# A change to a kernel

A Trainium2 kernel in Tile. Each change is traced through the code before it is run; then its result is given, and at the end why.

## The inputs

From the reference program:

~~~python
D_MODEL = 1024
BATCH = 1
SEQ = 1024
DEPTH = 2
DEC_BATCH = 8
DEC_SEQ = 16
PAST_LEN = 256
CHUNK = 64
HEAD_DIM = 64
N_HEADS_A = 8
BAND_CHUNKS = 8
BAND_PAST = BAND_CHUNKS * CHUNK
MAX_REL = 128
N_HEADS_B = 4
WIDTH_A = N_HEADS_A * HEAD_DIM
WIDTH_B = N_HEADS_B * 2 * HEAD_DIM
ATTN_IN = 3 * WIDTH_A + 3 * WIDTH_B
ATTN_OUT = WIDTH_A + WIDTH_B
CONV_WIDTH = 3
D_FF = -(-8 * D_MODEL // (3 * 256)) * 256
ROPE_THETA = 10000.0
EPS = 1e-6
Q_BLOCK = 128
NEG = -1e30
N_ATTN_LAYERS = (DEPTH + 1) // 2
N_CONV_LAYERS = DEPTH // 2
kernel_name = "chunk_stream_hybrid_band_diff_conv"
_drawn_inputs = setup_inputs
def setup_inputs(seed: int = 0) -> dict:
    key = jax.random.key(seed)
    ks = jax.random.split(key, 32)
    f = jnp.float32
    a_past = min(BAND_PAST, PAST_LEN)
    nrm = lambda k, shape, scale: jax.random.normal(k, shape, f) * scale
    return {
        'x_prompt': nrm(ks[0], (BATCH, SEQ, D_MODEL), 1.0),
        'x_sample': nrm(ks[1], (DEC_BATCH, DEC_SEQ, D_MODEL), 1.0),
        'cache_a_k': nrm(ks[2], (N_ATTN_LAYERS, DEC_BATCH, a_past, N_HEADS_A, HEAD_DIM), 1.0),
        'cache_a_v': nrm(ks[3], (N_ATTN_LAYERS, DEC_BATCH, a_past, N_HEADS_A, HEAD_DIM), 1.0),
        'cache_b_k': nrm(ks[4], (N_ATTN_LAYERS, DEC_BATCH, PAST_LEN, N_HEADS_B, 2, HEAD_DIM), 1.0),
        'cache_b_v': nrm(ks[5], (N_ATTN_LAYERS, DEC_BATCH, PAST_LEN, N_HEADS_B, 2 * HEAD_DIM), 1.0),
        'state_conv': nrm(ks[6], (N_CONV_LAYERS, DEC_BATCH, CONV_WIDTH - 1, D_MODEL), 1.0),
        'norm_mix': 1.0 + nrm(ks[7], (DEPTH, D_MODEL), 0.02),
        'norm_ffn': 1.0 + nrm(ks[8], (DEPTH, D_MODEL), 0.02),
        'norm_final': 1.0 + nrm(ks[9], (D_MODEL,), 0.02),
        'w_attn_in': nrm(ks[10], (N_ATTN_LAYERS, D_MODEL, ATTN_IN), D_MODEL ** -0.5),
        'w_attn_out': nrm(ks[11], (N_ATTN_LAYERS, ATTN_OUT, D_MODEL), ATTN_OUT ** -0.5),
        'rel_bias': nrm(ks[12], (N_ATTN_LAYERS, N_HEADS_A, 2 * MAX_REL + 1), 0.1),
        'lambda_q1': nrm(ks[13], (N_ATTN_LAYERS, HEAD_DIM), 0.1),
        'lambda_k1': nrm(ks[14], (N_ATTN_LAYERS, HEAD_DIM), 0.1),
        'lambda_q2': nrm(ks[15], (N_ATTN_LAYERS, HEAD_DIM), 0.1),
        'lambda_k2': nrm(ks[16], (N_ATTN_LAYERS, HEAD_DIM), 0.1),
        'subln_g': 1.0 + nrm(ks[17], (N_ATTN_LAYERS, 2 * HEAD_DIM), 0.02),
        'w_conv_in': nrm(ks[18], (N_CONV_LAYERS, D_MODEL, 3 * D_MODEL), D_MODEL ** -0.5),
        'conv_w': nrm(ks[19], (N_CONV_LAYERS, CONV_WIDTH, D_MODEL), CONV_WIDTH ** -0.5),
        'w_conv_out': nrm(ks[20], (N_CONV_LAYERS, D_MODEL, D_MODEL), D_MODEL ** -0.5),
        'w_ffn_gate': nrm(ks[21], (DEPTH, D_MODEL, D_FF), D_MODEL ** -0.5),
        'w_ffn_up': nrm(ks[22], (DEPTH, D_MODEL, D_FF), D_MODEL ** -0.5),
        'w_ffn_down': nrm(ks[23], (DEPTH, D_FF, D_MODEL), D_FF ** -0.5),
    }
def setup_inputs(seed=0):
    import zlib
    import numpy as np
    out = dict(_drawn_inputs(seed))
    spreads = {}
    factors = {'norm_ffn': 2.728, 'norm_final': 2.846, 'rel_bias': 7.019, 'subln_g': 3.652}
    for name, (base, spread) in spreads.items():
        noise = np.random.default_rng([zlib.crc32(name.encode()), seed]).standard_normal(out[name].shape)
        drawn = base * np.exp(spread * noise) if base else spread * noise
        out[name] = __import__('jax').numpy.asarray(drawn.astype(out[name].dtype))
    for name, factor in factors.items():
        out[name] = (out[name] * factor).astype(out[name].dtype)
    return out
~~~

## The kernel

This version passes the check below. Parts that the changes do not touch are left out, as marked.

~~~python
import heapq
import math
from contextlib import ExitStack
import numpy as np
import concourse.bass as bass
import concourse.tile as tile
from concourse import mybir
from concourse.masks import make_identity
F32 = mybir.dt.float32
F32R = mybir.dt.float32r
I32 = mybir.dt.int32
AF = mybir.ActivationFunctionType
ALU = mybir.AluOpType
DRAM = bass.MemoryType.DRAM
PSUM = bass.MemoryType.PSUM
P = 128
D = 1024
SEQ = 1024
DB, DS = 8, 16
NS = DB * DS
T = SEQ + NS
NB = 3
BLK = T // NB
KT = D // P
FF = 2816
FT = FF // P
PAST = 256
HD = 64
NHA, NHB = 8, 4
EPS = 1e-6
NEG = -1e30
LAM_INIT = 0.8 - 0.6 * math.exp(-0.0)
NY = 8
CHUNK = 4
PACE = 4.25
LAG = 8
TURN = 6
RBUFS = {"st": 6, "k": 2, "q": 2, "v": 4, "pT": 2, "ot": 2, "kc": 1, "vc": 1, "se": 3, "os": 2, "ks": 1, "qbd": 2, "vn": 1,
         "smask": 1, "bmask": 1, "rb": 3}
GBUFS = ({"bias": 2, "sb": 1, "e": 9}, {"tab": 2, "e": 5})
class Loom:
    def __init__(self):
        self.now, self.n, self.heap = 0, 0, []
    def spawn(self, gen, wait=0):
        self.n += 1
        heapq.heappush(self.heap, (self.now + wait, self.n, gen))
    def step(self):
        self.now += 1
        while self.heap and self.heap[0][0] <= self.now:
            at, n, gen = heapq.heappop(self.heap)
            wait = next(gen, None)
            if wait is not None:
                heapq.heappush(self.heap, (at + wait, n, gen))
    def drain(self):
        while self.heap:
            self.step()
class Banks:
    def __init__(self, tc, name, bufs):
        self.tc, self.name, self.bufs = tc, name, bufs
    def __enter__(self):
        self.stack = ExitStack().__enter__()
        self.pools = {t: self.stack.enter_context(self.tc.tile_pool(name=f"{self.name}{t}", bufs=n, space=PSUM, reuse_waits="tile")) for t, n in self.bufs.items()}
        return self
    def __exit__(self, *a):
        return self.stack.__exit__(*a)
    def tile(self, shape, dt, tag, name):
        return self.pools[tag].tile(shape, dt, tag=tag, name=name)
class K:
    def __init__(self, ctx, tc, i, o):
        self.tc, self.nc, self.i, self.o = tc, tc.nc, i, o
        self.ctx = ctx
        pool = lambda name, bufs, **kw: ctx.enter_context(tc.tile_pool(name=name, bufs=bufs, **kw))
        self.cp = pool("const", 1)
        self.tp = pool("tmp", 2)
        self.dp = pool("scratch", 1, space=DRAM)
        self.n = 0
        self.late = []
    def slot(self, name, shape=(P, T), dt=F32):
        self.n += 1
        return self.yp.tile(list(shape), dt, tag="y", name=f"{name}_{self.n}", bufs=NY)
    def tmp(self, name, shape, dt=F32, bufs=2):
        self.n += 1
        return self.tp.tile(list(shape), dt, tag=name, name=f"{name}_{self.n}", bufs=bufs)
    def get(self, tag, name, shape, dt=F32):
        self.n += 1
        pool, bufs = (self.rp, RBUFS[tag]) if tag in RBUFS else (self.gp, self.gbufs[tag])
        return pool.tile(list(shape), dt, tag=tag, name=f"{name}_{self.n}", bufs=bufs)
    def stage(self, name, dt=F32):
        return self.get("rb" if name == "rb" else "st", name, (P, BLK), dt)
    def early(self, name, dt=F32):
        return self.get({"sq": "ot", "ssq": "se", "diag": "pT", "rb": "rb"}[name], name, (P, BLK), dt)
    def small(self, name, dt=F32):
        self.n += 1
        return self.bp.tile([P, BLK], dt, tag=name, name=f"{name}_{self.n}", bufs=4 if name == "rb" else 2)
    def psum(self, pp, tag, shape=(P, BLK)):
        self.n += 1
        return pp.tile(list(shape), F32, tag=tag, name=f"ps_{tag}_{self.n}")
    def consts(self):
        nc, i, cp = self.nc, self.i, self.cp
        self.ident = cp.tile([P, P], F32, name="ident")
        make_identity(nc, self.ident)
        self.ones = cp.tile([P, P], F32, name="ones")
        nc.vector.memset(self.ones, 1.0)
        self.onesr = cp.tile([P, P], F32R, name="onesr")
        nc.vector.tensor_copy(self.onesr, self.ones)
        self.g = cp.tile([P, 5, KT], F32, name="gains")
        nc.sync.dma_start(self.g, i["gains"])
    def weights(self, src):
        nc = self.nc
        self.n += 1
        n = self.n
        raw = self.wp.tile([P, 8, P], F32, tag="wr", name=f"wr_{n}", bufs=2)
        nc.sync.dma_start(raw, src)
        hi = self.wp.tile([P, 8, P], F32R, tag="wh", name=f"wh_{n}", bufs=self.wbufs)
        lo = self.wp.tile([P, 8, P], F32R, tag="wl", name=f"wl_{n}", bufs=self.wbufs)
        nc.scalar.copy(hi, raw)
        nc.vector.tensor_tensor(lo, raw, hi.bitcast(F32), ALU.subtract)
        return hi, lo
    def mm3(self, ps, pairs, step=None):
        nc = self.nc
        n = len(pairs)
        for j, (wh, wl, xh, xl) in enumerate(pairs):
            nc.tensor.matmul(ps, wh, xh, start=(j == 0), stop=False)
            nc.tensor.matmul(ps, wh, xl, start=False, stop=False)
            nc.tensor.matmul(ps, wl, xh, start=False, stop=(j == n - 1))
            if step is not None:
                step()
        for late in self.late:
            late[0] -= 1
        due = [late for late in self.late if late[0] <= 0]
        self.late = [late for late in self.late if late[0] > 0]
        for late in due:
            late[1]()
    def product(self, ps, w, h, c, step=None):
        self.mm3(ps, [(w[0][:, k, :], w[1][:, k, :], h[k][0][:, c], h[k][1][:, c]) for k in range(KT)], step)
    def begin_norm(self, gi, htile, pp, tag, tmp=None, early=False):
        return {"gi": gi, "h": [None] * KT, "rb": [None] * NB, "acc": [None] * NB, "new": htile, "pp": pp, "tag": tag, "tmp": tmp or self.small, "early": early}
    def norm_tile(self, st, m, b, xb):
        nc = self.nc
        c = slice(b * BLK, (b + 1) * BLK)
        if st["new"] is not None:
            if st["h"][m] is None:
                st["h"][m] = (st["new"]("hh"), st["new"]("hl"))
            hi, lo = st["h"][m]
            gs = self.g[:, st["gi"], m:m + 1]
            if st["early"] and m % 2:
                nc.gpsimd.tensor_scalar(hi[:, c], xb, gs, 1.0, ALU.mult, ALU.mult)
            else:
                nc.scalar.activation(hi[:, c], xb, AF.Copy, scale=gs)
            nc.vector.scalar_tensor_tensor(lo[:, c], xb, gs, hi[:, c].bitcast(F32), ALU.mult, ALU.subtract)
        if not st["early"]:
            self.norm_sum(st, m, b, xb)
    def norm_sum(self, st, m, b, xb):
        nc = self.nc
        tp = st["tmp"]
        sq = tp("sq")
        nc.scalar.activation(sq, xb, AF.Square)
        if st["acc"][b] is None:
            st["acc"][b] = sq
        else:
            acc = tp("ssq")
            eng = nc.vector if (st["early"] and m % 3) or (st["new"] is None and m % 2) else nc.gpsimd
            eng.tensor_tensor(acc, st["acc"][b], sq, ALU.add)
            st["acc"][b] = acc
        if m == KT - 1:
            if st["early"]:
                self.norm_end(st, b)()
            elif b < NB - 1:
                self.late.append([3, lambda: self.late.append([5, self.norm_end(st, b)])])
            elif st["new"] is not None:
                self.late.append([1, lambda: self.late.append([2, self.norm_end(st, b)])])
            else:
                while self.late:
                    self.late.pop(0)[1]()
                self.norm_end(st, b)()
    def norm_end(self, st, b):
        tp = st["tmp"]
        ps = self.sums(st["pp"], st["tag"], st["acc"][b])
        r = self.rstd(ps[:, :3], D, *[self.tmp(t, (P, 3)) for t in "vty"])
        dg = self.diagonals(r, tp)
        def rest():
            q = self.spread(st["pp"], st["tag"], dg)
            rb = st["rb"][b] = tp("rb")
            self.nc.scalar.copy(rb, q)
            if "then" in st:
                st["then"](b, q, rb)
        return rest
    def sums(self, pp, tag, sq):
        ps = self.psum(pp, tag)
        for j in range(3):
            self.nc.tensor.matmul(ps[:, j:j + 1], sq[:, j * P:(j + 1) * P], self.ones[:, 0:1], start=True, stop=True)
        return ps
    def rstd(self, sums, width, v, t, y):
        ve = self.nc.vector
        ve.tensor_scalar(v, sums, 1.0 / width, EPS, ALU.mult, ALU.add)
        ve.tensor_scalar(t.bitcast(I32), v.bitcast(I32), 1, None, ALU.logical_shift_right)
        ve.tensor_scalar(y.bitcast(I32), t.bitcast(I32), -1.0, float(0x5F3759DF), ALU.mult, ALU.add)
        for _ in range(3):
            ve.scalar_tensor_tensor(t, y, -0.5, y, ALU.mult, ALU.mult)
            ve.tensor_tensor(t, t, v, ALU.mult)
            ve.scalar_tensor_tensor(y, t, 1.5, y, ALU.add, ALU.mult)
        return y
    def diagonals(self, r, tp):
# ... lines 204 to 208 left out
        for p in range(2):
            dg = tp("diag", F32R)
            for j in range(3):
                c, by = slice(j * P, (j + 1) * P), parts[:, p, j:j + 1].bitcast(F32)
                if p == 0:
                    nc.scalar.activation(dg[:, c], self.ident, AF.Copy, scale=by)
                else:
                    nc.gpsimd.tensor_scalar(dg[:, c], self.ident, by, 1.0, ALU.mult, ALU.mult)
            out.append(dg)
        return out
    def spread(self, pp, tag, dg):
        ps = self.psum(pp, tag)
        for p in range(2):
            self.nc.tensor.matmul(ps, self.onesr, dg[p], start=(p == 0), stop=(p == 1))
        return ps
    def accumulate(self, pp, x, y, wsrc, last=None, step=None, banks="g"):
        nc = self.nc
        nk = len(y)
        per = 8 // nk
        cut = [slice(b * BLK, (b + 1) * BLK) for b in range(NB)]
        def one(w, m, b):
            mm = m % per
            ps = self.psum(pp, banks[(m * NB + b) % len(banks)], (P, 512))[:, :BLK]
            self.mm3(ps, [(w[0][:, mm * nk + k, :], w[1][:, mm * nk + k, :], y[k][0][:, cut[b]], y[k][1][:, cut[b]]) for k in range(nk)], step)
            nc.vector.tensor_tensor(x[m][:, cut[b]], ps, x[m][:, cut[b]], ALU.add)
        if last is None:
            for mg in range(KT // per):
                w = self.weights(wsrc[mg])
                for m in range(mg * per, (mg + 1) * per):
                    for b in range(NB):
                        one(w, m, b)
        else:
            w = [self.weights(wsrc[mg]) for mg in range(KT // per)]
            for b in range(NB):
                for m in range(KT):
                    one(w[m // per], m, b)
                    last(m, b)
    def split(self, src):
        nc = self.nc
        hi = self.slot("sh", dt=F32R)
        lo = self.slot("sl", dt=F32R)
        nc.scalar.copy(hi, src)
        nc.vector.tensor_tensor(lo, src, hi.bitcast(F32), ALU.subtract)
        return hi, lo
    def lam(self):
        nc, i, cp = self.nc, self.i, self.cp
        lt = self.get("st", "lamin", (P, 4, HD))
        src = i["lam"]
        nc.sync.dma_start(lt, bass.AP(src.tensor, src.offset, [[0, P], [HD, 4], [1, HD]]))
        sm = cp.tile([P, 2], F32, name="lamsm")
        for j in range(2):
# ... lines 260 to 262 left out
        lam = cp.tile([P, 1], F32, name="lam")
# ... lines 264 to 266 left out
        pm = cp.tile([P, 2], F32, name="pm")
        nc.sync.dma_start(pm, i["parity"])
        lc = cp.tile([P, 1], F32, name="lamc")
        nc.vector.tensor_scalar(lc, pm[:, 1:2], lam, pm[:, 0:1], ALU.mult, ALU.add)
        self.lamc = lc
        sg = cp.tile([P, 1], F32, name="sublg")
        nc.sync.dma_start(sg, i["subln"])
        gs = cp.tile([P, 1], F32, name="subls")
        nc.vector.tensor_scalar(gs, sg, 1.0 - LAM_INIT, None, ALU.mult)
        self.gsub = gs
    def tables(self, rb):
        nc, i = self.nc, self.i
        t = [self.get("tab", nm, (P, T)) for nm in ("cos", "sin")]
        self.rot = []
        for b in range(NB):
            c = slice(b * BLK, (b + 1) * BLK)
            for z, nm in zip(t, ("cos", "sin")):
                nc.sync.dma_start(z[:, c], i[nm][:, c])
            nc.vector.tensor_tensor(t[0][:, c], t[0][:, c], rb[b], ALU.mult)
            nc.gpsimd.tensor_tensor(t[1][:, c], t[1][:, c], rb[b], ALU.mult)
            self.rot.append((t[0][:, c], t[1][:, c]))
    def project(self, pp, st, g, ft, loom, order, w, banks=""):
        nc, i = self.nc, self.i
        h = st["h"]
        u = {}
        tag = "e" if banks else "st"
        for n, (kind, b) in enumerate(order):
            if kind not in w:
                w[kind] = self.weights(i["w_in"][12 * g + 4 * kind + ft])
            c = slice(b * BLK, (b + 1) * BLK)
            ps = self.psum(pp, (banks + "g" * len(order))[n], (P, 512))[:, :BLK]
            self.product(ps, w[kind], h, c, loom.step)
            rb = st["rb"][b]
            z = self.get(tag, "z", (P, BLK))
            np_ = BLK if b < 2 else SEQ - 2 * BLK
            if kind == 2:
                nc.vector.tensor_tensor(z, ps, rb, ALU.mult)
                self.out_v(g, ft, b, z)
                loom.spawn(self.token_v(pp, g, u, b, z), 5)
                continue
            if g == 0:
                nc.vector.tensor_tensor(z, ps, rb, ALU.mult)
            else:
                if self.rot is None:
                    self.tables(st["rb"])
                sw = self.get(tag, "sw", (P, BLK))
                for q in range(4):
                    y = (q ^ 1) * 32
                    nc.scalar.copy(sw[q * 32:(q + 1) * 32, :], ps[y:y + 32, :])
                nc.vector.tensor_tensor(z, ps, self.rot[b][0], ALU.mult)
                nc.gpsimd.tensor_tensor(sw, sw, self.rot[b][1], ALU.mult)
                nc.gpsimd.tensor_tensor(z, z, sw, ALU.add)
            hi = self.get("st", "zh", (P, BLK), F32R)
            lo = self.get("st", "zl", (P, BLK), F32R)
            by = 0.125 if kind == 0 else 1.0
            nc.gpsimd.tensor_scalar(hi, z, by, 1.0, ALU.mult, ALU.mult)
            nc.vector.scalar_tensor_tensor(lo, z, by, hi.bitcast(F32), ALU.mult, ALU.subtract)
            pc = slice(b * BLK, b * BLK + np_)
            nc.sync.dma_start(self.qkd[kind][0][g][ft][:, pc], hi[:, :np_].bitcast(F32))
            nc.sync.dma_start(self.qkd[kind][1][g][ft][:, pc], lo[:, :np_].bitcast(F32))
            if kind == 1:
                self.out_k(g, ft, b, z, np_)
            if b == 2:
                zs = z[:, np_:]
                if kind == 1:
                    u["ks"] = self.get("ks", "ks", (P, NS))
                    nc.gpsimd.tensor_scalar(u["ks"], zs, 1.0, 1.0, ALU.mult, ALU.mult)
                else:
                    qb = self.get("qbd", "qbd", (P, DB, 2, DS))
                    nc.gpsimd.memset(qb, 0.0)
                    for half in range(2):
                        d = slice(half * HD, half * HD + HD)
# ... lines 339 to 341 left out
    def token_v(self, pp, g, u, b, z):
        pt = self.psum(pp, "t", (P, 512))
        for j in range(3):
            self.nc.tensor.transpose(pt[:, j * P:(j + 1) * P], z[:, j * P:(j + 1) * P], self.ident)
        self.split_v(g, u, b, pt)
        return
        yield
    def out_k(self, g, ft, b, z, np_):
        nc, o = self.nc, self.o
        first = SEQ - 512 if g == 0 else 0
        dst = o["akp" if g == 0 else "bkp"][ft]
        self.out_cols(dst, z, b, np_, first)
        if b == 2:
            nc.sync.dma_start(o["aks" if g == 0 else "bks"][ft], z[:, np_:])
    def out_v(self, g, ft, b, z):
        nc, o = self.nc, self.o
        first = SEQ - 512 if g == 0 else 0
        np_ = BLK if b < 2 else SEQ - 2 * BLK
        self.out_cols(o["avp" if g == 0 else "bvp"][ft], z, b, np_, first)
        if b == 2:
            nc.sync.dma_start(o["avs" if g == 0 else "bvs"][ft], z[:, np_:])
    def out_cols(self, dst, z, b, np_, first):
        a = max(first, b * BLK)
        e = b * BLK + np_
        if e > a:
            self.nc.sync.dma_start(dst[:, a - first:e - first], z[:, a - b * BLK:np_])
    def split_v(self, g, u, b, pt):
# ... lines 369 to 372 left out
        k = slice(3 * b, 3 * b + nt)
        src = pt[:, :nt * P].rearrange("p (k f) -> p k f", f=P)
        if g == 0:
            for hh in range(2):
                v = u["v"][hh]
                s = src[:, :, hh * HD:(hh + 1) * HD]
                nc.scalar.copy(v[:, k, :HD], s)
                nc.vector.tensor_tensor(v[:, k, HD:], s, v[:, k, :HD].bitcast(F32), ALU.subtract)
        else:
            vh, vl = u["v"]
            nc.scalar.copy(vh[:, k, :], src)
            nc.vector.tensor_tensor(vl[:, k, :], src, vh[:, k, :].bitcast(F32), ALU.subtract)
        if b == 2:
            u["vn"] = self.get("vn", "vn", (P, P))
            nc.scalar.copy(u["vn"], pt[:, nt * P:(nt + 1) * P])
    def load_k(self, g, h):
        nc = self.nc
        ft, rows = h // 2, slice((h % 2) * HD, (h % 2) * HD + HD)
        ks = self.get("k", "k", (P, SEQ), F32R)
        for p in range(2):
            nc.sync.dma_start(ks[p * HD:(p + 1) * HD, :].bitcast(F32), self.qkd[1][p][g][ft, rows, :])
        return ks
    def load_q(self, q, g, h, c):
        nc = self.nc
        ft, rows = h // 2, slice((h % 2) * HD, (h % 2) * HD + HD)
        for p in range(2):
            for half in range(2):
                nc.sync.dma_start(q[half * HD:(half + 1) * HD, p, :].bitcast(F32), self.qkd[0][p][g][ft, rows, c])
# ... lines 401 to 468 left out
    def split_p(self, pt, parts, zero):
        nc = self.nc
        both = self.get("pT", "pT", (P, 2, 512), F32R)
        if zero is not None:
            nc.gpsimd.memset(both[:, :, zero].bitcast(F32), 0.0)
        for c in parts:
            nc.scalar.copy(both[:, 0, c], pt[:, c])
            nc.vector.tensor_tensor(both[:, 1, c], pt[:, c], both[:, 0, c].bitcast(F32), ALU.subtract)
        return both
    def values_a(self, pp, loom, vs, tiles, ft, hh, gr):
# ... lines 479 to 481 left out
        fills = ([0], [1], [2, 3]) if gr == 0 else ([4], [3], [5], [2], [1, 6], [0, 7])
        def out(fill, pos, both, last):
            for kt in fill:
                a, z = pos[kt]
# ... lines 486 to 547 left out
    def sample(self, pp, loom, g, ft, u):
# ... lines 549 to 556 left out
        for half in range(2):
# ... lines 558 to 574 left out
            if g == 1:
                nc.vector.tensor_tensor(rc, rc, self.lamc, ALU.mult)
            nc.gpsimd.tensor_scalar(e, e, rc, 1.0, ALU.mult, ALU.mult)
            yield LAG
            pt = self.psum(pp, "t", (P, 512))[:, :3 * P].rearrange("p (k q) -> p k q", q=P)
# ... lines 580 to 582 left out
            nc.scalar.copy(eT, pt)
            wd = 32
            if g == 1:
                ev = eT.rearrange("p k (b m t) -> p k b m t", b=4, m=2)
                aT = self.get("se", "saT", (P, 3, 4, DS))
                for kt in range(3):
                    nc.vector.tensor_tensor(aT[:, kt], ev[:, kt, :, 0, :], ev[:, kt, :, 1, :], ALU.subtract)
                wd = DS
                eT = aT.rearrange("p k b t -> p k (b t)")
            yield TURN
            po = self.psum(pp, "t", (P, 512))
            kn = 0 if half == 0 else 2
            nc.tensor.matmul(po[:, :4 * wd], u["vn"], eT[:, kn, :], start=True, stop=False, skip_group_check=True)
            for b in range(4):
                c = slice(b * wd, (b + 1) * wd)
                for kt in range(2):
                    nc.tensor.matmul(po[:, c], v[:, b, kt, :], eT[:, old // P + kt, c], start=False, stop=(kt == 1), skip_group_check=True)
# ... lines 600 to 609 left out
    def subln(self, pp, h):
        nc = self.nc
        for b in range(NB):
            c = slice(b * BLK, (b + 1) * BLK)
            o = self.get("st", "ob", (P, BLK))
            nc.sync.dma_start(o, self.od[1][h][:, c])
            sq = self.get("st", "osq", (P, BLK))
            nc.scalar.activation(sq, o, AF.Square)
            yield 11
            ps = self.sums(pp, "t", sq)
            r = self.rstd(ps[:, :3], 2 * HD, *[self.tmp(t, (P, 3)) for t in "vty"])
            dg = self.diagonals(r, self.stage)
# ... lines 622 to 625 left out
    def attention(self, c):
        nc, i, tc = self.nc, self.i, self.tc
        dp = self.dp
        qk = lambda nm, w: dp.tile([4, P, w], F32, name=nm)
        self.qkd = [[[qk(f"s{kind}{p}{g}", SEQ) for g in range(2)] for p in range(2)] for kind in range(2)]
        self.od = [qk(f"o{g}", T) for g in range(2)]
        self.on = qk("on", T)
# ... lines 633 to 635 left out
        pool = lambda st_, name, **kw: st_.enter_context(tc.tile_pool(name=name, bufs=1, reuse_waits="tile", **kw))
        self.wp = pool(right, "w1", side="right")
        self.wbufs = 2
        self.rp = pool(right, "attn", side="right")
        pp = right.enter_context(Banks(tc, "ps1", {"g": 2, "s": 3, "t": 2, "v": 1}))
        group = ExitStack()
        hst = ExitStack()
        hp = pool(hst, "h1")
        def new(name):
            self.n += 1
            return hp.tile([P, T], F32R, tag="h", name=f"{name}_{self.n}", bufs=2 * KT)
        st = self.begin_norm(0, new, pp, "t", self.early, early=True)
        self.gp, self.gbufs = pool(group, "attn1", side="right"), GBUFS[1]
        w0 = {}
        for b in range(NB):
            if b < 2:
                w0[1 - b] = self.weights(i["w_in"][12 + 4 * (1 - b)])
            xs = []
            for m in range(KT):
                xb = self.get(("e", "q", "k", "v")[m % 4], "x0", (P, BLK))
                nc.sync.dma_start(xb, i["xT"][m][:, b * BLK:(b + 1) * BLK])
                self.norm_tile(st, m, b, xb)
                xs.append(xb)
            for m in range(KT):
                self.norm_sum(st, m, b, xs[m])
        self.smask = self.get("smask", "smask", (P, 512))
        nc.sync.dma_start(self.smask, i["smask"])
        self.bmask = self.get("bmask", "bmask", (P, 576))
        nc.gpsimd.memset(self.bmask, 0.0)
        nc.gpsimd.memset(self.bmask[0:HD, 512:576], NEG)
        self.lam()
        def switch():
            group.close()
            self.gp, self.gbufs = pool(group, "attn0", side="right"), GBUFS[0]
            return
            yield
        plain = [(kind, b) for kind in (1, 0, 2) for b in range(NB)]
        for g in (1, 0):
            for ft in range(4):
                order = plain
                if g == 1 and ft == 0:
                    order = [(kind, b) for b in range(NB) for kind in (1, 0)] + plain[6:]
                u = self.project(pp, st, g, ft, loom, order, w0, "ggsssv" if w0 else "")
# ... lines 679 to 691 left out
        for m in range(KT):
            x.append(xp.tile([P, T], F32, tag=f"x{m}", name=f"x_{m}"))
        self.yp = pool(c, "y")
        def heads(src, which):
            out = []
            for h in which:
                hi, lo = self.slot("oh", dt=F32R), self.slot("ol", dt=F32R)
                for b in range(NB):
                    cc = slice(b * BLK, (b + 1) * BLK)
                    t = self.get("st", "o", (P, BLK))
                    nc.sync.dma_start(t, src[h][:, cc])
                    nc.scalar.copy(hi[:, cc], t)
                    nc.vector.tensor_tensor(lo[:, cc], t, hi[:, cc].bitcast(F32), ALU.subtract)
                out.append((hi, lo))
            return out
        y0 = heads(self.on, (0, 1))
        for m in range(KT):
            nc.sync.dma_start(x[m], i["xT"][m])
        y1 = heads(self.on, (2, 3))
        self.accumulate(pp, x, y0, i["w_ao"][2], step=loom.step)
        y0 = heads(self.od[0], (0, 1))
        self.accumulate(pp, x, y1, i["w_ao"][3], step=loom.step)
        loom.drain()
        y1 = heads(self.od[0], (2, 3))
        self.accumulate(pp, x, y0, i["w_ao"][0], banks="gs")
        group.close()
        right.close()
        return x, y1
    def ffn(self, pp, li, x, st, last):
        nc, i = self.nc, self.i
        h = st["h"]
        groups = [list(range(a, min(a + CHUNK, FT))) for a in range(0, FT, CHUNK)]
        for c, fts in enumerate(groups):
            ys = []
            for f in fts:
                wg = self.weights(i["w_gu"][li, f, 0])
                wu = self.weights(i["w_gu"][li, f, 1])
                yh = self.slot("yh", dt=F32R)
                yl = self.slot("yl", dt=F32R)
                for b in range(NB):
                    cs = slice(b * BLK, (b + 1) * BLK)
                    pg = self.psum(pp, "g")
                    self.product(pg, wg, h, cs)
                    pu = self.psum(pp, "g")
                    self.product(pu, wu, h, cs)
                    rb = st["rb"][b]
                    tg = self.small("tg")
                    nc.vector.tensor_tensor(tg, pg, rb, ALU.mult)
                    nc.scalar.activation(tg, tg, AF.Silu)
                    tu = self.small("tu")
                    nc.vector.tensor_tensor(tu, pu, rb, ALU.mult)
                    nc.vector.tensor_tensor(tu, tg, tu, ALU.mult)
                    nc.scalar.copy(yh[:, cs], tu)
                    nc.vector.tensor_tensor(yl[:, cs], tu, yh[:, cs].bitcast(F32), ALU.subtract)
                ys.append((yh, yl))
            self.accumulate(pp, x, ys, i["w_down"][li][c], last if c == len(groups) - 1 else None)
    def conv(self, pp, x, st, last):
        nc, i, o = self.nc, self.i, self.o
        W = SEQ + 2
        SW = DS + 2
        h, rb = st["h"], st["rb"]
        tok = lambda z: z.rearrange("p (b t) -> p b t", t=DS)
        cuts = [slice(b * BLK, (b + 1) * BLK) for b in range(NB)]
        fts = 0
        for nk, wsrc in ((2, i["w_cout"][z]) for z in range(4)):
            ys = []
            for f in range(fts, fts + nk):
                def product(kind, b):
                    ps = self.psum(pp, "g")
                    self.product(ps, w[kind], h, cuts[b])
                    return ps
                cc = self.slot("cc")
                w = {}
                w[1] = self.weights(i["w_cin"][8 + f])
                for b in range(NB):
                    nc.vector.tensor_tensor(cc[:, cuts[b]], product(1, b), rb[b], ALU.mult)
                w[2] = self.weights(i["w_cin"][16 + f])
                xi = self.slot("xi", (P, W + DB * SW))
                xp = xi[:, :W]
                xs = xi[:, W:].rearrange("p (b t) -> p b t", t=SW)
                nc.gpsimd.memset(xp[:, 0:2], 0.0)
                nc.sync.dma_start(xs[:, :, 0:2], i["cstate"][f])
                for b in range(NB):
                    nc.vector.tensor_tensor(cc[:, cuts[b]], product(2, b), cc[:, cuts[b]], ALU.mult)
                    a = b * BLK
                    n = BLK if b < 2 else SEQ - a
                    nc.gpsimd.tensor_tensor(xp[:, 2 + a:2 + a + n], cc[:, a:a + n], rb[b][:, :n], ALU.mult)
                    if b == 2:
                        nc.gpsimd.tensor_tensor(xs[:, :, 2:], tok(cc[:, SEQ:]), tok(rb[b][:, n:]), ALU.mult)
                nc.sync.dma_start(o["cp"][f], xp[:, SEQ:SEQ + 2])
                nc.sync.dma_start(o["cs"][f], xs[:, :, DS:DS + 2])
                cv = cc
                cvs = tok(cv[:, SEQ:])
                tap = [self.cw[:, j, f:f + 1] for j in range(3)]
                nc.gpsimd.tensor_scalar(cv[:, :SEQ], xp[:, 2:], tap[2], 1.0, ALU.mult, ALU.mult)
                nc.gpsimd.tensor_scalar(cvs, xs[:, :, 2:], tap[2], 1.0, ALU.mult, ALU.mult)
                for j in (1, 0):
                    nc.vector.scalar_tensor_tensor(cv[:, :SEQ], xp[:, j:j + SEQ], tap[j], cv[:, :SEQ], ALU.mult, ALU.add)
                    nc.vector.scalar_tensor_tensor(cvs, xs[:, :, j:j + DS], tap[j], cvs, ALU.mult, ALU.add)
                for b in range(NB):
                    nc.gpsimd.tensor_tensor(cv[:, cuts[b]], cv[:, cuts[b]], rb[b], ALU.mult)
                w[0] = self.weights(i["w_cin"][f])
                for b in range(NB):
                    nc.vector.tensor_tensor(cv[:, cuts[b]], product(0, b), cv[:, cuts[b]], ALU.mult)
                ys.append(self.split(cv))
            fts += nk
            self.accumulate(pp, x, ys, wsrc, last if fts == KT else None)
    def run(self):
        nc, i, o, tc = self.nc, self.i, self.o, self.tc
        self.consts()
        c = self.ctx.enter_context(ExitStack())
        x, y = self.attention(c)
        with ExitStack() as c:
            pool = lambda name, **kw: c.enter_context(tc.tile_pool(name=name, bufs=1, side="right", reuse_waits="tile", **kw))
            self.wp = pool("w2")
            self.wbufs = 3
            self.bp = pool("blk")
            hp = pool("h2")
            pp = c.enter_context(Banks(tc, "ps2", {"g": 6, "n": 2}))
            col = lambda t, b: t[:, b * BLK:(b + 1) * BLK]
            def new(name):
                self.n += 1
                return hp.tile([P, T], F32R, tag="h", name=f"{name}_{self.n}", bufs=2 * KT)
            self.cw = self.tmp("convw", (P, 3, KT), bufs=1)
            nc.sync.dma_start(self.cw, i["convw"])
            st1 = self.begin_norm(1, new, pp, "n")
            self.accumulate(pp, x, y, i["w_ao"][1], lambda m, b: self.norm_tile(st1, m, b, col(x[m], b)))
            st2 = self.begin_norm(2, new, pp, "n")
            self.ffn(pp, 0, x, st1, lambda m, b: self.norm_tile(st2, m, b, col(x[m], b)))
            st3 = self.begin_norm(3, new, pp, "n")
            self.conv(pp, x, st2, lambda m, b: self.norm_tile(st3, m, b, col(x[m], b)))
            st4 = self.begin_norm(4, None, pp, "n")
            def final(b, q, rb):
                for m in (6, 7, 0, 1, 2, 3, 4, 5):
                    xb = col(x[m], b)
                    g = self.g[:, 4, m:m + 1]
                    if m > 5:
                        nc.gpsimd.tensor_scalar(xb, xb, g, 1.0, ALU.mult, ALU.mult)
                        nc.gpsimd.tensor_tensor(xb, xb, rb, ALU.mult)
                    else:
                        nc.vector.scalar_tensor_tensor(xb, xb, g, q, ALU.mult, ALU.mult)
                    nc.sync.dma_start(col(o["yT"][m], b), xb)
            st4["then"] = final
            last = lambda m, b: self.norm_tile(st4, m, b, col(x[m], b))
            self.ffn(pp, 1, x, st3, last)
def layouts(inp):
    a = {k: np.asarray(v) for k, v in inp.items()}
    c = np.ascontiguousarray
    cat = np.concatenate
    d = {}
    x = cat([a["x_prompt"].reshape(SEQ, D), a["x_sample"].reshape(NS, D)], 0)
    d["xT"] = c(x.T).reshape(KT, P, T)
    col = lambda v: v.reshape(KT, P).T
    d["gains"] = c(np.stack([col(a["norm_mix"][0]), col(a["norm_ffn"][0]), col(a["norm_mix"][1]), col(a["norm_ffn"][1]), col(a["norm_final"])], 1))
    d["convw"] = c(np.stack([col(a["conv_w"][0, j]) for j in range(3)], 1))
    w = a["w_attn_in"][0]
    d["w_in"] = c(w.reshape(KT, P, 24, P).transpose(2, 1, 0, 3))
    def acc(wm, nk):
        k = wm.shape[0] // P
        per = 8 // nk
        z = wm.reshape(k // nk, nk, P, KT // per, per, P)
        return c(z.transpose(0, 3, 2, 4, 1, 5)).reshape(k // nk, KT // per, P, 8, P)
    d["w_ao"] = acc(a["w_attn_out"][0], 2)
    d["w_cout"] = acc(a["w_conv_out"][0], 2)
    d["w_cin"] = c(a["w_conv_in"][0].reshape(KT, P, 24, P).transpose(2, 1, 0, 3))
    gu = np.stack([a["w_ffn_gate"], a["w_ffn_up"]], 1)
    d["w_gu"] = c(gu.reshape(2, 2, KT, P, FT, P).transpose(0, 4, 1, 3, 2, 5))
    d["w_down4"] = np.stack([acc(a["w_ffn_down"][l][:2560], 4) for l in range(2)])
    d["w_down2"] = np.stack([acc(a["w_ffn_down"][l][2560:], 2) for l in range(2)])
    tab = a["rel_bias"][0]
    def rel(off, nq, nk):
        return tab[:, np.clip(off + np.arange(nq)[:, None] - np.arange(nk)[None, :], -128, 128) + 128]
    d["bias_p"] = c(rel(512, P, 640))
    old, new = rel(PAST, DS, PAST), rel(0, DS, DS)
    rows = lambda z: z.reshape(4, 1, 2, DS, -1).repeat(4, 1).reshape(4, P, -1)
    old, new = rows(old), rows(np.tile(new, (1, 1, DB)))
    d["bias_s"] = c(cat([new[:, :, :P], old, new[:, :, :P]], 2))
    off = np.where(np.arange(P)[:, None] // 32 == np.arange(P)[None, :] // DS, 0.0, NEG).astype(np.float32)
    m = np.full((P, P), NEG, np.float32)
    sm = [m.copy(), m.copy()]
    sm[0][:, :64] = off[:, :64]
    sm[1][:, 64:] = off[:, :64]
    d["smask"] = c(cat([sm[0], np.zeros((P, PAST), np.float32), sm[1]], 1))
    d["lam"] = c(np.stack([a["lambda_q1"][0], a["lambda_k1"][0], a["lambda_q2"][0], a["lambda_k2"][0]]))
    d["subln"] = c(a["subln_g"][0].reshape(P, 1))
    par = (np.arange(P) // DS) % 2
    d["parity"] = c(np.stack([1 - par, par], 1).astype(np.float32))
    pos = cat([np.arange(SEQ), np.tile(PAST + np.arange(DS), DB)]).astype(np.float32)
    inv = (np.float32(10000.0) ** (-np.arange(32, dtype=np.float32) / np.float32(32))).astype(np.float32)
    ang = (pos[None, :] * inv[:, None]).astype(np.float32)
    d["cos"] = c(np.tile(np.cos(ang), (4, 1)).astype(np.float32))
    s = np.sin(ang).astype(np.float32)
    d["sin"] = c(cat([-s, s, -s, s], 0))
    ck = [a["cache_a_k"][0].reshape(2, 4, PAST, 4, P), a["cache_b_k"][0].reshape(2, 4, PAST, 4, P)]
    d["ck"] = c(np.stack([z.transpose(3, 0, 4, 1, 2) for z in ck]))
    cv = [a["cache_a_v"][0].reshape(2, 4, 2, P, 4, P), a["cache_b_v"][0].reshape(2, 4, 2, P, 4, P)]
    d["cv"] = c(np.stack([z.transpose(4, 0, 3, 1, 2, 5) for z in cv]))
    d["cstate"] = c(a["state_conv"][0].transpose(2, 0, 1).reshape(KT, P, DB, 2))
    return d
OUTS = {
    "yT": (KT, P, T), "akp": (4, P, 512), "aks": (4, P, NS), "avp": (4, P, 512), "avs": (4, P, NS),
    "bkp": (4, P, SEQ), "bks": (4, P, NS), "bvp": (4, P, SEQ), "bvs": (4, P, NS),
    "cp": (KT, P, 2), "cs": (KT, P, DB, 2),
}
def results(r):
    c = np.ascontiguousarray
    y = r["yT"].reshape(D, T).T
    kT = lambda z, n: c(z.reshape(512, n).T)
    return (
        c(y[:SEQ]).reshape(1, SEQ, D), c(y[SEQ:]).reshape(DB, DS, D),
# ... lines 902 to 905 left out
        kT(r["bks"], NS).reshape(1, DB, DS, NHB, 2, HD), kT(r["bvs"], NS).reshape(1, DB, DS, NHB, 2 * HD),
        c(r["cs"].reshape(D, DB, 2).transpose(1, 2, 0)).reshape(1, DB, 2, D),
    )
def kernel(**inputs):
    import concourse.bacc as _bacc
    import concourse.tile as _tile
    from concourse.bass_utils import run_bass_kernel_spmd as _run
    d = layouts(inputs)
    nc = _bacc.Bacc("TRN2", target_bir_lowering=False, num_devices=1)
    arrays, i, o = {}, {}, {}
    for name, a in d.items():
        arrays[f"in_{name}"] = a
        i[name] = nc.dram_tensor(f"in_{name}", a.shape, mybir.dt.from_np(a.dtype), kind="ExternalInput").ap()
    for name, shape in OUTS.items():
        o[name] = nc.dram_tensor(f"out_{name}", shape, F32, kind="ExternalOutput").ap()
    i["w_down"] = [[i["w_down4"][l, cc] for cc in range(5)] + [i["w_down2"][l, 0]] for l in range(2)]
    with _tile.TileContext(nc) as tc:
        with ExitStack() as ctx:
            K(ctx, tc, i, o).run()
    r = _run(nc, [arrays], core_ids=[0])
    return results({name: r.results[0][f"out_{name}"] for name in OUTS})
~~~

## The check

Each version is built for the chip and then run in the instruction-level simulator with its race detector on. The run must end, and the outputs must be finite and agree with the reference within bounds. A version can fail by a data race, a semaphore race, a deadlock, NaN or inf, wrong values, a read of memory that it has not written, or a refusal by the build. The simulator fills memory that was never written with NaN and refuses most reads of bytes that still belong to an earlier tile. Tile gives a tile its slot at its first write; tiles of one tag take their slots in the order in which the code first writes them, while other ready work may be reordered; a deadlock over slots is found when the kernel is built.

## Change 1, to the kernel above

~~~diff
--- before.py
+++ after.py
@@ -31,7 +31,7 @@
 NEG = -1e30
 LAM_INIT = 0.8 - 0.6 * math.exp(-0.0)
 NY = 8
-CHUNK = 4
+CHUNKS = (4, 4, 4, 4, 2, 4)
 PACE = 4.25
 LAG = 8
 TURN = 6
@@ -105,14 +105,17 @@
         nc.vector.tensor_copy(self.onesr, self.ones)
         self.g = cp.tile([P, 5, KT], F32, name="gains")
         nc.sync.dma_start(self.g, i["gains"])
-    def weights(self, src):
+    def weights(self, src, spare=None):
         nc = self.nc
         self.n += 1
         n = self.n
         raw = self.wp.tile([P, 8, P], F32, tag="wr", name=f"wr_{n}", bufs=2)
         nc.sync.dma_start(raw, src)
-        hi = self.wp.tile([P, 8, P], F32R, tag="wh", name=f"wh_{n}", bufs=self.wbufs)
-        lo = self.wp.tile([P, 8, P], F32R, tag="wl", name=f"wl_{n}", bufs=self.wbufs)
+        if spare is None:
+            hi = self.wp.tile([P, 8, P], F32R, tag="wh", name=f"wh_{n}", bufs=self.wbufs)
+            lo = self.wp.tile([P, 8, P], F32R, tag="wl", name=f"wl_{n}", bufs=self.wbufs)
+        else:
+            hi, lo = spare("wh", (P, 8, P)), spare("wl", (P, 8, P))
         nc.scalar.copy(hi, raw)
         nc.vector.tensor_tensor(lo, raw, hi.bitcast(F32), ALU.subtract)
         return hi, lo
@@ -159,20 +162,21 @@
             st["acc"][b] = sq
         else:
             acc = tp("ssq")
-            eng = nc.vector if (st["early"] and m % 3) or (st["new"] is None and m % 2) else nc.gpsimd
+            eng = nc.vector if (st["early"] and m % 3) or (st["new"] is None and (m % 2 or m > 5)) else nc.gpsimd
             eng.tensor_tensor(acc, st["acc"][b], sq, ALU.add)
             st["acc"][b] = acc
         if m == KT - 1:
             if st["early"]:
                 self.norm_end(st, b)()
+            elif st["new"] is not None:
+                self.late.append([2, lambda: self.late.append([1, self.norm_end(st, b)])])
             elif b < NB - 1:
-                self.late.append([3, lambda: self.late.append([5, self.norm_end(st, b)])])
-            elif st["new"] is not None:
-                self.late.append([1, lambda: self.late.append([2, self.norm_end(st, b)])])
+                self.late.append([2, lambda: self.late.append([3, self.norm_end(st, b)])])
             else:
+                rest = self.norm_end(st, b)
                 while self.late:
                     self.late.pop(0)[1]()
-                self.norm_end(st, b)()
+                rest()
     def norm_end(self, st, b):
         tp = st["tmp"]
         ps = self.sums(st["pp"], st["tag"], st["acc"][b])
@@ -221,7 +225,7 @@
         for p in range(2):
             self.nc.tensor.matmul(ps, self.onesr, dg[p], start=(p == 0), stop=(p == 1))
         return ps
-    def accumulate(self, pp, x, y, wsrc, last=None, step=None, banks="g"):
+    def accumulate(self, pp, x, y, wsrc, last=None, step=None, banks="g", spare=None):
         nc = self.nc
         nk = len(y)
         per = 8 // nk
@@ -231,14 +235,16 @@
             ps = self.psum(pp, banks[(m * NB + b) % len(banks)], (P, 512))[:, :BLK]
             self.mm3(ps, [(w[0][:, mm * nk + k, :], w[1][:, mm * nk + k, :], y[k][0][:, cut[b]], y[k][1][:, cut[b]]) for k in range(nk)], step)
             nc.vector.tensor_tensor(x[m][:, cut[b]], ps, x[m][:, cut[b]], ALU.add)
-        if last is None:
+        if spare is None:
             for mg in range(KT // per):
                 w = self.weights(wsrc[mg])
                 for m in range(mg * per, (mg + 1) * per):
                     for b in range(NB):
                         one(w, m, b)
+                        if last is not None:
+                            last(m, b)
         else:
-            w = [self.weights(wsrc[mg]) for mg in range(KT // per)]
+            w = [self.weights(wsrc[mg], spare) for mg in range(KT // per)]
             for b in range(NB):
                 for m in range(KT):
                     one(w[m // per], m, b)
@@ -717,11 +723,14 @@
         group.close()
         right.close()
         return x, y1
-    def ffn(self, pp, li, x, st, last):
+    def ffn(self, pp, li, x, st, last, spare=None):
         nc, i = self.nc, self.i
         h = st["h"]
-        groups = [list(range(a, min(a + CHUNK, FT))) for a in range(0, FT, CHUNK)]
-        for c, fts in enumerate(groups):
+        f0 = 0
+        for c, nk in enumerate(CHUNKS):
+            fts = range(f0, f0 + nk)
+            f0 += nk
+            end = f0 == FT
             ys = []
             for f in fts:
                 wg = self.weights(i["w_gu"][li, f, 0])
@@ -744,7 +753,7 @@
                     nc.scalar.copy(yh[:, cs], tu)
                     nc.vector.tensor_tensor(yl[:, cs], tu, yh[:, cs].bitcast(F32), ALU.subtract)
                 ys.append((yh, yl))
-            self.accumulate(pp, x, ys, i["w_down"][li][c], last if c == len(groups) - 1 else None)
+            self.accumulate(pp, x, ys, i["w_down"][li][c], last if end else None, spare=spare if end else None)
     def conv(self, pp, x, st, last):
         nc, i, o = self.nc, self.i, self.o
         W = SEQ + 2
@@ -809,9 +818,9 @@
             hp = pool("h2")
             pp = c.enter_context(Banks(tc, "ps2", {"g": 6, "n": 2}))
             col = lambda t, b: t[:, b * BLK:(b + 1) * BLK]
-            def new(name):
+            def new(name, shape=(P, T)):
                 self.n += 1
-                return hp.tile([P, T], F32R, tag="h", name=f"{name}_{self.n}", bufs=2 * KT)
+                return hp.tile(list(shape), F32R, tag="h", name=f"{name}_{self.n}", bufs=2 * KT)
             self.cw = self.tmp("convw", (P, 3, KT), bufs=1)
             nc.sync.dma_start(self.cw, i["convw"])
             st1 = self.begin_norm(1, new, pp, "n")
@@ -833,7 +842,7 @@
                     nc.sync.dma_start(col(o["yT"][m], b), xb)
             st4["then"] = final
             last = lambda m, b: self.norm_tile(st4, m, b, col(x[m], b))
-            self.ffn(pp, 1, x, st3, last)
+            self.ffn(pp, 1, x, st3, last, new)
 def layouts(inp):
     a = {k: np.asarray(v) for k, v in inp.items()}
     c = np.ascontiguousarray
@@ -856,8 +865,9 @@
     d["w_cin"] = c(a["w_conv_in"][0].reshape(KT, P, 24, P).transpose(2, 1, 0, 3))
     gu = np.stack([a["w_ffn_gate"], a["w_ffn_up"]], 1)
     d["w_gu"] = c(gu.reshape(2, 2, KT, P, FT, P).transpose(0, 4, 1, 3, 2, 5))
-    d["w_down4"] = np.stack([acc(a["w_ffn_down"][l][:2560], 4) for l in range(2)])
-    d["w_down2"] = np.stack([acc(a["w_ffn_down"][l][2560:], 2) for l in range(2)])
+    wd, cut = a["w_ffn_down"], [P * sum(CHUNKS[:z]) for z in range(len(CHUNKS) + 1)]
+    for c_, nk in enumerate(CHUNKS):
+        d[f"w_down{c_}"] = np.stack([acc(wd[l][cut[c_]:cut[c_ + 1]], nk)[0] for l in range(2)])
     tab = a["rel_bias"][0]
     def rel(off, nq, nk):
         return tab[:, np.clip(off + np.arange(nq)[:, None] - np.arange(nk)[None, :], -128, 128) + 128]
@@ -918,7 +928,7 @@
         i[name] = nc.dram_tensor(f"in_{name}", a.shape, mybir.dt.from_np(a.dtype), kind="ExternalInput").ap()
     for name, shape in OUTS.items():
         o[name] = nc.dram_tensor(f"out_{name}", shape, F32, kind="ExternalOutput").ap()
-    i["w_down"] = [[i["w_down4"][l, cc] for cc in range(5)] + [i["w_down2"][l, 0]] for l in range(2)]
+    i["w_down"] = [[i[f"w_down{z}"][l] for z in range(len(CHUNKS))] for l in range(2)]
     with _tile.TileContext(nc) as tc:
         with ExitStack() as ctx:
             K(ctx, tc, i, o).run()
~~~

### Trace

1. The diff, hunk by hunk.
- `CHUNK = 4` becomes `CHUNKS = (4, 4, 4, 4, 2, 4)`.
- `weights` gains `spare`; with it, hi and lo come from `spare(...)` instead of tags "wh"/"wl".
- `norm_sum`: for `st["new"] is None`, m = 6 also goes to VectorE; the delays in `self.late` change; the final `norm_end` is called before pending entries are popped.
- `accumulate` gains `spare`; the branch on `last is None` becomes a branch on `spare is None`, and `last(m, b)` is called inside the m-outer, b-inner loop.
- `ffn` walks CHUNKS with `f0` and passes `spare` for the last group.
- `new` gains a shape, still tag "h", 16 buffers.
- The second `ffn` call passes `new` as spare.
- `layouts` and `kernel` make six arrays `in_w_down0..5`.

2. Are the weight layouts right? The sum of CHUNKS is 22 = FT. The cuts are 0, 512, 1024, 1536, 2048, 2304, 2816 rows. For nk = 4, `acc` has k = 4 and per = 2, giving (1, 4, P, 8, P), and `[0]` leaves (4, P, 8, P). For nk = 2, (1, 2, P, 8, P) gives (2, P, 8, P). `i["w_down"]` takes `i[f"w_down{z}"][l]`, so `wsrc[mg]` is (P, 8, P). Names and extents match `for c_, nk in enumerate(CHUNKS)`. `end = f0 == FT` is true only at c = 5. This closes.

3. Do the slots of "y" hold? A group of four makes eight tiles, NY = 8, and a group of two makes four. Each new tile waits for the preceding `accumulate`, which precedes it in program order. In `conv` the groups are unchanged. Closed by those counts.

4. Do the spare weights collide with st3's h? Sixteen h tiles are live until the products of f = 21. The four `self.weights(wsrc[mg], spare)` calls take eight tiles of (P, 8, P), 4096 bytes per partition against 4608 for (P, T), so the slot size does not grow. They come after every product of that ffn in program order, and `st4` has `new` None, so no later tile of "h" competes. The raw tag has two buffers, and each raw tile is released by its copy and its subtract. This closes with Tile's wait on each slot's release.

5. Are the new delays early enough for the reads of `rb`? Take m = 7 of st1. b = 0 is queued with 2, the product of (7, 1) leaves 1, that of (7, 2) brings it due; its lambda calls `norm_end` and appends `rest` with 1. b = 1 is then at 1, and b = 2 is queued with 2. The first product of the ffn makes b = 1's `norm_end` and b = 0's `rest` due, so `rb[0]` exists. The second product gives b = 1's `rest` and b = 2's `norm_end`; the third gives b = 2's `rest`. `rb = st["rb"][b]` follows two products per block, so all three exist in time. In `conv`, `product(1, b)` is evaluated before `rb[b]`, and product b + 1 sets `rb[b]`. The names are set before their reads.

6. In that order b = 1's `norm_end` writes "diag" tiles before b = 0's `spread` reads the earlier pair, with two buffers. Is that a cycle? The spread needs its own diagonals, already written, a bank of "n" freed by an earlier `rstd`, and its turn in "n" behind b = 1's sums, which need neither the spread nor the new diagonals. The new diagonals wait for the spread, but the spread does not wait for them. No cycle arises from what is printed; part of `diagonals` is left out.

7. The order of blocks in `norm_sum` is next. In the kernel before, `for b in range(NB): for m in range(KT)` ran one sum of squares to its end before another began. The new branch, used by every caller without spare, runs

`for m in range(mg * per, (mg + 1) * per):` / `for b in range(NB):` / `one(w, m, b)` / `last(m, b)`

so three running sums, `st["acc"][0..2]`, are open together. How many buffers do they have? `begin_norm(1, new, pp, "n")` passes no tmp, so tp is `self.small`, which gives `bufs=4 if name == "rb" else 2`. Tags "sq" and "ssq" have two slots each, and the diff leaves that line alone.

8. First trips, for st1 in `self.accumulate(pp, x, y, i["w_ao"][1], lambda ...)`, nk = 2, per = 4:
- m = 0, b = 0: `sq = tp("sq")`, S1, slot 0; `st["acc"][0] = S1`.
- m = 0, b = 1: S2, slot 1; `st["acc"][1] = S2`.
- m = 0, b = 2: S3 needs a third slot; it must wait for the release of S1 or S2.
- m = 1, b = 0: S4, then `eng.tensor_tensor(acc, st["acc"][b], sq, ALU.add)` reads S1 and S4. This is S1's last reader.
- m = 1, b = 1: S5, and the add that reads S2 and S5.

9. Could S1 be freed before S3 is written? Its last reader needs S4. Tiles of one tag are first written in code order, so S4's Square comes after S3's. S3 waits for S1's or S2's release; S1 waits for an add that needs S4, and S2 for an add that needs S5; S4 and S5 wait behind S3. The cycle holds on every schedule: no other work can release S1. The spare slots of other tags do not help, since "sq" has its own two.

10. Would a middle or last trip be better? Even with the first trip past, "ssq" holds A0, A1 and needs A2 for b = 2 at m = 1, while A0 is read only at m = 2, b = 0 by the add whose output is the fourth ssq tile. That output also comes after A2's write, so the same kind of cycle follows in the second tag. The `norm_sum` calls in the early phase use `self.early` and finish a block before the next, so they are not affected. The calls for st2 and st3 repeat the fault.

11. Does st4 suffer? Its ffn has `spare`, so the b-outer branch runs and one chain is open at a time. The engine choice adds m = 6 on VectorE (7 is already odd); operands are SBUF fp32, legal there. `rest = self.norm_end(st, b)` before the pops adds one bank of "n"; b = 1's entries (2 then 3 products) have run within the eight products of b = 2. This place closes.

12. Weighing. The layouts, the spare tiles and the delays hold. The "sq" tag is certain: three accumulators live at once in two slots, first met at st1's third `norm_tile`, with no data race or bad value needed. The forecast is a deadlock over slots, which the build should find while scheduling, before any simulated run.

Verdict before the run: it deadlocks (chance of passing: 3 in 100).

### Result

The version deadlocked.

~~~text
DeadlockException: Deadlock detected!
Tile sq_2017_8775 (needed by I-8776, InstActivation from kernel.py::160) is waiting for a slot of tag 'sq' of pool 'blk' (bufs=2); all of that tag's slots are held by sq_2013_8751, sq_2015_8763.
Tile ps_g_2143_9398 (needed by I-9399, InstMatmult from kernel.py::126) is waiting for a slot of tag 'g' of pool 'ps2g' (bufs=6); all of that tag's slots are held by ps_g_2107_9135, ps_g_2117_9195, ps_g_2129_9263, ps_g_2132_9293, ps_g_2135_9326, ps_g_2136_9351.
Tile wh_2156_9580 (needed by I-9582, InstTensorCopy from kernel.py::119) is waiting for a slot of tag 'wh' of pool 'w2' (bufs=3); all of that tag's slots are held by wh_2139_9386, wh_2140_9392, wh_2155_9574.
Tile wr_2172_9766 (needed by I-9767, InstDMACopy from kernel.py::113) is waiting for a slot of tag 'wr' of pool 'w2' (bufs=2); all of that tag's slots are held by wr_2156_9578, wr_2171_9760.
If the tiles on a line above must be live at the same time, raise bufs= for their tag or give some of them another tag.
  line 932, in kernel: with _tile.TileContext(nc) as tc:
~~~

## Trying a fix

Step 9 found it: `sq_2017` is its S3, and `sq_2013` and `sq_2015`, its S1 and S2, hold both slots of `sq` in pool `blk` (bufs=2). Step 10's `ssq` cycle must be mended too. Three chains need three accumulator slots and separate transient squares.

~~~diff
--- before.py
+++ after.py
@@ -92,5 +92,5 @@
     def small(self, name, dt=F32):
         self.n += 1
-        return self.bp.tile([P, BLK], dt, tag=name, name=f"{name}_{self.n}", bufs=4 if name == "rb" else 2)
+        return self.bp.tile([P, BLK], dt, tag=name, name=f"{name}_{self.n}", bufs={"rb": 4, "ssq": 3}.get(name, 2))
     def psum(self, pp, tag, shape=(P, BLK)):
         self.n += 1
@@ -157,10 +157,10 @@
         nc = self.nc
         tp = st["tmp"]
-        sq = tp("sq")
+        sq = tp("ssq" if st["acc"][b] is None and not st["early"] else "sq")
         nc.scalar.activation(sq, xb, AF.Square)
         if st["acc"][b] is None:
             st["acc"][b] = sq
         else:
-            acc = tp("ssq")
+            acc = tp("ssq") if st["early"] else st["acc"][b]
             eng = nc.vector if (st["early"] and m % 3) or (st["new"] is None and (m % 2 or m > 5)) else nc.gpsimd
             eng.tensor_tensor(acc, st["acc"][b], sq, ALU.add)
~~~

Each block's first square becomes its accumulator in `ssq`, which has three slots, and later squares are added to it in place. A square in `sq` is then released by its own add, so two slots suffice. The space grows by one tile, 1536 bytes per partition, where separate outputs with the first squares kept in `sq` need four tiles more. The remaining risk is a fault hidden in the new delays or the spare weights; the counts in steps 4 to 6 speak against one. Chance of passing: 87 in 100.

The patched version passed the check.

The run confirms that three `ssq` slots with in-place adds, and two `sq` slots, let the three open chains be scheduled; it was not made on a chip. The patch cures the fault for the check and gives up no part of the change. An add already waited for the sum before it, so the printed code shows no overlap lost. The `ssq` half was not run alone, nor was the `sq` half.

## Why change 1 failed

The deciding rule is the checker's stated one: a tile takes its slot at its first write, and tiles of one tag are first written in code order. A held tile whose last reader needs a later tile of the same tag therefore cannot make room for an earlier one. In the first kernel two slots were enough, because the path with `last` ran b outermost and finished one block's sum before the next began.

On a chip. The build stops while the instructions are being ordered, so no program exists and nothing reaches a chip.

The trace in hindsight. The trace's forecast was right, and steps 7 to 9 decided it.

Step 3 is false in "Each new tile waits for the preceding `accumulate`": the group of two uses four of eight slots, so the last group's first four tiles can take the four others, freed by the accumulation before that. Its closing still holds. Step 11 is false in "adds one bank of "n"": as that step itself counts, the queue is empty by then, so `norm_end` and `rest` take the same banks in the same order as before. Its closing holds too.

Step 10's second cycle, in "ssq", was not met on its own. The patched version removes its separate outputs outside the early phase, and three slots hold the open sums. Step 6 noted left-out lines of `diagonals`. The patched version keeps the lines behind steps 2 to 6, and in step 11's place the block order, the engine choice and `rest`, so its pass settles those doubts for the check.

To carry over. When a change swaps loop nesting so that several running accumulators stay open together, recount the slots of each tag in the chain: one per open accumulator that the tag holds, plus one for the tile being formed unless the tag holds only sums that are updated in place, and one more if transient squares and separately written sums share the tag.
